# Two-layer modulated trunk: gated FFN, three-branch token mixer, gated FFN

A Trainium2 kernel in Tile, and a series of changes to it. Each change is traced through the code, then its result is given.

Each of two layers runs an FFN, a mixer (retention, gated recurrence and state-space scan) and a second FFN on 256 tokens of width 1024. Weight pieces are loaded by SP into `raw` tiles (`RB` = 3 slots), split into F32R high and low parts in `wh` and `wl` tiles (`HB` = 4 slots), and multiplied by `mm3` as three matmuls into PSUM. Between blocks of matmuls `slot()` converts and loads pieces, runs queued work and pops paced background items. Those items multiply `ada_w` by `cond`; `fin` then reduces each vector into a row of `modFM`, and `gate_row` stores gate rows in DRAM. The Python queues fix the order in which the code issues this work, while Tile supplies semaphores and gives tiles their slots.

## The inputs

The reference program's inputs, by name, type and shape:

~~~text
x: float32 [1, 256, 1024]
c: float32 [1, 1024]
positions: int32 [1, 256]
ada_w: float32 [2, 1024, 9216]
ada_b: float32 [2, 9216]
ln_g: float32 [2, 3, 1024]
ln_b: float32 [2, 3, 1024]
ffn1_w1: float32 [2, 1024, 2816]
ffn1_w3: float32 [2, 1024, 2816]
ffn1_w2: float32 [2, 2816, 1024]
mix_w_in: float32 [2, 1024, 2560]
conv_w: float32 [2, 4, 384]
conv_b: float32 [2, 384]
lru_wa: float32 [2, 6, 64, 64]
lru_ba: float32 [2, 384]
lru_wx: float32 [2, 6, 64, 64]
lru_bx: float32 [2, 384]
lru_lam: float32 [2, 384]
ret_gn_g: float32 [2, 384]
ret_gn_b: float32 [2, 384]
ssm_lam_re: float32 [2, 16, 64]
ssm_lam_im: float32 [2, 16, 64]
ssm_log_step: float32 [2, 16]
ssm_b_re: float32 [2, 16, 64, 16]
ssm_b_im: float32 [2, 16, 64, 16]
ssm_c_re: float32 [2, 16, 16, 64]
ssm_c_im: float32 [2, 16, 16, 64]
ssm_d: float32 [2, 256]
ssm_w_glu: float32 [2, 256, 256]
ssm_b_glu: float32 [2, 256]
mix_w_out: float32 [2, 1024, 1024]
ffn2_w1: float32 [2, 1024, 2816]
ffn2_w3: float32 [2, 1024, 2816]
ffn2_w2: float32 [2, 2816, 1024]
~~~

## The kernel

This version passes the check below. Parts that the changes do not touch are left out, as marked.

~~~python
import math
from contextlib import ExitStack
import concourse.bass as bass
import concourse.tile as tile
from concourse import mybir
from concourse._compat import with_exitstack
F32 = mybir.dt.float32
F32R = mybir.dt.float32r
I32 = mybir.dt.int32
AF = mybir.ActivationFunctionType
ALU = mybir.AluOpType
PSUM = bass.MemoryType.PSUM
L, D, T, FF = 2, 1024, 256, 2816
KD = D // 128
H, DH, CH = 6, 64, 128
ALPHA = (2.0 * L) ** 0.25
EPS = 1e-5
MAGIC = 1.5 * 2.0 ** 23
TWO_PI = 2.0 * math.pi
PI_IN = 3.1415925
C_ID, C_MASK, C_QD, C_KD, C_INV, C_END = 0, 128, 896, 1280, 1286, 1318
R_LNG, R_LNB, R_CW, R_CB, R_BA, R_BX, R_LAM = 0, 24, 48, 60, 63, 66, 69
R_SD, R_BG, R_LR, R_LI, R_LS, R_C = 72, 74, 76, 84, 96, 104
def _cw_parts():
    import numpy as np
    parts, rest = [], TWO_PI
    for _ in range(3):
        m, e = math.frexp(rest)
        p = math.floor(m * 2 ** 11) / 2 ** 11 * 2.0 ** e
        parts.append(p)
        rest -= p
    parts.append(float(np.float32(rest)))
    return parts
CW = _cw_parts()
def _consts():
# ... lines 36 to 48 left out
    c[:, C_INV:C_END] = (10000.0 ** (-(np.arange(half, dtype=np.float32) / np.float32(half)).astype(np.float64)))[None, :]
    return c
FFN_SLOTS = 21
HB = 4
RB = 3
@with_exitstack
def trunk_kernel(ctx: ExitStack, tc: tile.TileContext, a: dict, cst: bass.AP, out: bass.AP):
    nc = tc.nc
    V, S, G, PE, SP = nc.vector, nc.scalar, nc.gpsimd, nc.tensor, nc.sync
    cp = ctx.enter_context(tc.tile_pool(name="cp", bufs=1))
    wp = ctx.enter_context(tc.tile_pool(name="wp", bufs=HB))
    s4 = ctx.enter_context(tc.tile_pool(name="s4", bufs=15))
    s2 = ctx.enter_context(tc.tile_pool(name="s2", bufs=12))
    sm = ctx.enter_context(tc.tile_pool(name="sm", bufs=6))
    pr = ctx.enter_context(tc.tile_pool(name="pr", bufs=4, space=PSUM))
    py = ctx.enter_context(tc.tile_pool(name="py", bufs=2, space=PSUM))
    dp = ctx.enter_context(tc.tile_pool(name="dp", bufs=1, space=bass.MemoryType.DRAM))
    def t4(shape, name, dt=F32):
        return s4.tile(shape, dt, tag="s4", name=name)
    def t2(shape, name, dt=F32):
        return s2.tile(shape, dt, tag="s2", name=name)
    def small(shape, name):
        return sm.tile(shape, F32, tag="sm", name=name)
    def tiny(shape, name):
        return sm.tile(shape, F32, tag="ti", name=name, bufs=10)
    def bank(name):
        return pr.tile([128, 512], F32, tag="r", name=name)
    def acc2(name):
        return py.tile([128, 1024], F32, tag="y", name=name)
    cs = cp.tile([128, C_END], F32, name="cs")
    ident = cs[:, C_ID:C_ID + 128]
    cond = cp.tile([128, KD], F32, name="cond")
    hpi = cp.tile([128, 1], F32, name="hpi")
    mhalf = cp.tile([128, 6], F32, name="mhalf")
    PT = cp.tile([128, L, 128], F32, name="PT")
    abT = cp.tile([128, L, 72], F32, name="abT")
    x_res = cp.tile([128, 2, D], F32, name="x_res")
    xTh = cp.tile([128, 2, KD, 128], F32R, name="xTh")
    xTl = cp.tile([128, 2, KD, 128], F32R, name="xTl")
    modFM = cp.tile([128, L, 12, KD], F32, name="modFM")
    SB = cp.tile([128, L, 3, 2, KD], F32, name="SB")
    rc = cp.tile([128, 2, 32], F32, name="rc")
    rs = cp.tile([128, 2, 2, 32], F32, name="rs")
    sp8 = cp.tile([128, 2, L, 3], F32, name="sp8")
    ssmq = cp.tile([128, L, 8, 3], F32, name="ssmq")
    cs8 = cp.tile([128, 2, L, 8, 8], F32, name="cs8")
    gates = cp.tile([128, 2, 3, 128], F32, name="gates")
    glu = cp.tile([128, 2, 256], F32, name="glu")
    gn = cp.tile([128, 2, 384], F32, name="gn")
    BT = cp.tile([128, 2, 2, 128], F32, name="BT")
    CT = cp.tile([128, 3, 8, 2, 16], F32, name="CT")
    gtd = {}
    def fm(l, row, n):
        return PT[:, l, row:row + n]
    def reduce_turns(x, k, u):
        V.tensor_scalar(k, x, 1.0 / (TWO_PI * u), MAGIC, op0=ALU.mult, op1=ALU.add)
        V.tensor_scalar(k, k, MAGIC, None, op0=ALU.subtract)
        for p in CW:
            V.scalar_tensor_tensor(out=x, in0=k, scalar=-p * u, in1=x, op0=ALU.mult, op1=ALU.add)
    def clamp_pi(x):
        V.tensor_scalar(x, x, PI_IN, -PI_IN, op0=ALU.min, op1=ALU.max)
    def cosine(dst, tmp, x):
        S.activation(tmp, x, AF.Abs)
        S.activation(dst, tmp, AF.Sin, bias=hpi, scale=-1.0)
    class Piece:
        def __init__(self, shape, src, nm, lo_eng):
            self.raw = wp.tile([128, 2048], F32, tag="raw", name=nm, bufs=RB)
            self.shape, self.nm, self.lo_eng = shape, nm, lo_eng
            n = shape[0] * shape[1]
            SP.dma_start(self.raw[:, :n].rearrange("p (k f) -> p k f", k=shape[0]), src)
        def convert(self):
            n = self.shape[0] * self.shape[1]
            hi = wp.tile([128, 2048], F32R, tag="wh", name=self.nm + "h")
            lo = wp.tile([128, 2048], F32R, tag="wl", name=self.nm + "l")
            S.copy(hi[:, :n], self.raw[:, :n])
            self.lo_eng.tensor_tensor(lo[:, :n], self.raw[:, :n], hi[:, :n].bitcast(F32), op=ALU.subtract)
            self.hi = hi[:, :n].rearrange("p (k f) -> p k f", k=self.shape[0])
            self.lo = lo[:, :n].rearrange("p (k f) -> p k f", k=self.shape[0])
    descs = []
    def add_desc(shape, src, nm, eng=None):
        descs.append((shape, src, nm, eng or V))
    def rows_k(w, r0, r1, c0, c1):
        return w[r0:r1, c0:c1].rearrange("(k p) f -> p k f", p=128)
    def ffn_descs(l, s):
        w1, w3, w2 = [a[f"ffn{1 if s == 0 else 2}_{n}"][l] for n in ("w1", "w3", "w2")]
        for c in range(5):
            for w, nm in ((w1, "w1"), (w3, "w3")):
                if l == s == 0 and (c == 0 or (c == 1 and nm == "w1")):
                    continue
                for h in range(2):
                    add_desc([4, 512], rows_k(w, h * 512, h * 512 + 512, 512 * c, 512 * c + 512), f"{nm}{l}{s}{c}{h}",
                             G if c == 0 and nm == "w3" else None)
            if c:
                for i in range(2):
# ... lines 143 to 149 left out
    OUT_ORDER = [(0, 1), (6, 7), (2, 3), (4, 5)]
    def mixer_descs(l):
        win, wout = a["mix_w_in"][l], a["mix_w_out"][l]
        def cols(c0, nm, eng=None):
            add_desc([8, 256], rows_k(win, 0, D, c0, c0 + 256), f"{nm}{l}", eng)
# ... lines 155 to 163 left out
    for l in range(L):
        ffn_descs(l, 0)
        mixer_descs(l)
        ffn_descs(l, 2)
    st = {"next": 0, "live": 0, "ring": 0}
    loaded, ready = [], []
    def load_next():
        loaded.append(Piece(*descs[st["next"]]))
        st["next"] += 1
    def convert_next():
        if not loaded:
            load_next()
        ready.append(loaded.pop(0))
        ready[-1].convert()
        st["live"] += 1
    def pump():
        while len(loaded) + st["ring"] < RB and st["next"] < len(descs):
            load_next()
    def take():
        if not ready:
            convert_next()
        return ready.pop(0)
    def release(n=1):
        st["live"] -= n
    evq, postq, finq, bgq, adaq, lateq, stepq = [], [], [], [], [], [], []
    rate = [0.0, 0.0]
    def run(q):
        items, q[:] = list(q), []
        for f in items:
            f()
    def set_bg(items, slots, wait=0):
        bgq.extend(items)
        rate[0] = len(bgq) / slots
        rate[1] = -wait * rate[0]
    def room():
        return len(loaded) + st["ring"] < RB
    def slot():
        run(evq)
        while st["live"] < HB and loaded:
            convert_next()
        rate[1] += rate[0]
        run(lateq)
        run(adaq)
        if stepq:
            stepq.pop(0)()
        while rate[1] >= 1.0 and bgq and room():
            bgq.pop(0)()
            rate[1] -= 1.0
        pump()
    def flush_bg():
        while bgq:
            while not room():
                convert_next()
            bgq.pop(0)()
            run(adaq)
        run(adaq)
        run(lateq)
        while stepq:
            stepq.pop(0)()
    def mm3(o, lh, ll, rh, rl, start, stop):
        PE.matmul(o, lh, rh, start=start, stop=False)
        PE.matmul(o, lh, rl, start=False, stop=False)
        PE.matmul(o, ll, rh, start=False, stop=stop)
    def add_cond(acc, raw, kk, first, on_v):
        ck = cond[:, kk:kk + 1]
        if first:
            S.activation(acc, raw, AF.Identity, scale=ck)
        elif on_v:
            V.scalar_tensor_tensor(out=acc, in0=raw, scalar=ck, in1=acc, op0=ALU.mult, op1=ALU.add)
        else:
            S.activation(raw, raw, AF.Identity, scale=ck)
            G.tensor_tensor(acc, acc, raw, op=ALU.add)
    def ada_vec(l, j, ring=False, chain=False):
        box = {}
        def item(q):
            if ring:
                rr = wp.tile([128, 2048], F32, tag="raw", name=f"adar{l}_{j}_{q}", bufs=RB)
                rr = rr.rearrange("p (k f) -> p k f", k=2)
                SP.dma_start(rr, rows_k(a["ada_w"][l], q * 256, q * 256 + 256, j * D, (j + 1) * D))
                raws = [rr[:, k, :] for k in range(2)]
                st["ring"] += 1
            else:
                raws = [t4([128, D], f"adaw{l}_{j}_{2 * q + k}") for k in range(2)]
                for k in range(2):
                    kk = 2 * q + k
                    SP.dma_start(raws[k], a["ada_w"][l, kk * 128:(kk + 1) * 128, j * D:(j + 1) * D])
            adaq.append(lambda: part(q, raws))
        def part(q, raws):
            st["ring"] -= ring
            if q == 0:
                box["a"] = box["g"] = t4([128, D], f"ada{l}_{j}")
                if not chain:
                    box["g"] = t4([128, D], f"adg{l}_{j}")
            acc, acg = box["a"], box["g"]
            if q == 0:
                V.tensor_scalar(acc, raws[0], cond[:, 0:1], None, op0=ALU.mult)
            else:
                add_cond(acc, raws[0], 2 * q, False, True)
            add_cond(acg, raws[1], 2 * q + 1, q == 0 and not chain, False)
            if q == 3:
                (finq if chain else lateq).append(fin if chain else join)
        def join():
            G.tensor_tensor(box["a"], box["a"], box["g"], op=ALU.add)
            finq.append(fin)
        def fin():
            aa = box["a"]
            for h in range(2):
                ps = bank(f"adas{l}_{j}{h}")
                for k in range(4):
                    kk = 4 * h + k
                    PE.transpose(ps[:, k * 128:(k + 1) * 128], aa[:, kk * 128:(kk + 1) * 128], ident)
                V.tensor_reduce(modFM[:, l, j, 4 * h:4 * h + 4], ps.rearrange("p (k t) -> p k t", k=4),
                                axis=mybir.AxisListType.X, op=ALU.add)
            V.tensor_tensor(modFM[:, l, j, :], modFM[:, l, j, :], abT[:, l, 8 * j:8 * j + 8], op=ALU.add)
            if j % 3 == 2:
                finq.append(gate_row)
        def gate_row():
            pt = bank(f"gtt{l}_{j}")
            PE.transpose(pt[0:32, 0:128], modFM[:, l, j:j + 4, :].rearrange("p j k -> p (j k)"), ident)
            row = small([32, 128], f"gtr{l}_{j}")
            S.mul(row, pt[0:32, 0:128], 1.0 if j == 5 else 0.5)
            gtd[l, j // 3] = dp.tile([D], F32, name=f"gtd{l}_{j}")
            SP.dma_start(gtd[l, j // 3].rearrange("(k p) -> k p", p=128), row[0:8, :])
        return [lambda q=q: item(q) for q in range(4)]
    def ln_of(l, s):
        return (l, s - 1) if s else ((l - 1, 2) if l else None)
    def make_SB(l, s):
        sh, sc = modFM[:, l, 3 * s, :], modFM[:, l, 3 * s + 1, :]
# ... lines 292 to 296 left out
        else:
            pl, ps = prev
            V.tensor_tensor(Bo, So, fm(pl, R_LNB + 8 * ps, 8), op=ALU.mult)
            V.tensor_tensor(Bo, Bo, sh, op=ALU.add)
            V.tensor_tensor(So, So, fm(pl, R_LNG + 8 * ps, 8), op=ALU.mult)
    def scale_half(l, s, t, h, src, eng):
        m = t2([128, 4, 128], f"m{l}{s}{t}{h}")
# ... lines 304 to 314 left out
        else:
            S.copy(hi, m)
        return m
    def split_half(t, h, m):
        V.tensor_tensor(xTl[:, t, 4 * h:4 * h + 4, :], m, xTh[:, t, 4 * h:4 * h + 4, :].bitcast(F32), op=ALU.subtract)
    def to_features(l, s, t):
        pss = []
        for h in range(2):
            ps = bank(f"xt{l}{s}{t}{h}")
            for k in range(4):
                kk = 4 * h + k
                PE.transpose(ps[:, k * 128:(k + 1) * 128], x_res[:, t, kk * 128:(kk + 1) * 128], ident)
            pss.append(ps)
        ms = [scale_half(l, s, t, h, pss[h], (V, S)[h]) for h in range(2)]
        for h in range(2):
            split_half(t, h, ms[h])
    def bcast_row(src, nm):
        b = t4([128, D], nm)
        SP.dma_start(b, src.rearrange("(o f) -> o f", o=1).to_broadcast([128, D]))
        return b
    class End:
        def __init__(self, l, s, nxt):
            self.l, self.s, self.nxt = l, s, nxt
            self.gt = bcast_row(gtd[l, s], f"gt{l}{s}")
            self.g = bcast_row(a["ln_g"][l, s], f"lng{l}{s}")
            self.b = bcast_row(a["ln_b"][l, s], f"lnb{l}{s}")
# ... lines 341 to 364 left out
        def features(self, t):
            if self.nxt is None:
                return
            to_features(*self.nxt, t)
            xr = x_res[:, t, :]
            G.tensor_tensor(xr, xr, self.g, op=ALU.mult)
            G.tensor_tensor(xr, xr, self.b, op=ALU.add)
    def ffn(l, s, nxt, xT1, late, begin=None):
        widths = [512] * 5 + [256]
        y = []
        h1, h3, hb, sl, gT = {}, {}, {}, {}, {}
        def up(ps, t, p, ks, n):
            for k in ks:
                kk = k % p.hi.shape[1]
                mm3(ps[:, :n], xTh[:, t, k, :], xTl[:, t, k, :], p.hi[:, kk, :], p.lo[:, kk, :], k == 0, k == KD - 1)
        def silu(c, t):
            n = widths[c]
            sl[t] = t2([128, 512], f"sl{l}{s}{c}{t}")
            S.activation(sl[t][:, :n], h1[t][:, :n], AF.Silu)
        def gate(c, t):
            n = widths[c]
            g = sl[t]
            V.tensor_tensor(g[:, :n], h3[t][:, :n], g[:, :n], op=ALU.mult)
            postq.append(lambda: trans(c, t, g))
# ... lines 389 to 393 left out
            def evac():
                gh = t2([128, 512], f"gh{l}{s}{c}{t}", F32R)
                gl = t2([128, 512], f"gl{l}{s}{c}{t}", F32R)
                S.copy(gh[:, :n], ps[:, :n])
                V.tensor_tensor(gl[:, :n], ps[:, :n], gh[:, :n].bitcast(F32), op=ALU.subtract)
                gT[c, t] = (gh, gl)
# ... lines 400 to 513 left out
    def param_exps():
# ... lines 515 to 521 left out
        pb.update(e=e, dt=dt)
    def param_steps():
        lr, li = PT[:, :, R_LR:R_LR + 8], PT[:, :, R_LI:R_LI + 8]
        sh = [128, L, 8]
# ... lines 526 to 534 left out
        def angles2():
            ang = pb["ang"]
            reduce_turns(ang, pb["k"][:, 0:64 + 8 * L], 1.0)
            clamp_pi(ang)
# ... lines 539 to 590 left out
    def mix_params(l, P):
        box = {}
        def load():
# ... lines 594 to 606 left out
            for i, nm in enumerate(("ssm_c_re", "ssm_c_im")):
                cn = ld[:, 1 + i, :].rearrange("p (u d s) -> p u d s", u=2, d=2)
                src = a[nm][l].rearrange("(u g) h s -> (g h) u s", u=2)
                for d in range(2):
                    SP.dma_start(cn[:, :, d, :], src)
                box["c"].append(cn)
            box["E"] = [wk[:, i, :].rearrange("p (j g h) -> p j g h", g=2, h=16) for i in range(2)]
            box["p"] = [wk[:, 2 + i, :].rearrange("p (i j h) -> p i j h", i=2, h=16) for i in range(2)]
            for i in range(2):
                G.memset(box["E"][i], 0.0)
        def b_coef():
# ... lines 618 to 624 left out
            for par in range(2):
                ph = slice(par * 64, par * 64 + 64)
                V.tensor_tensor(box["E"][0][ph, :, par, :], pre[ph, 0], pim[ph, 1], op=ALU.subtract)
                V.tensor_tensor(box["E"][1][ph, :, par, :], pre[ph, 1], pim[ph, 0], op=ALU.add)
            finq.append(bc_trans)
        def bc_trans():
            for i in range(2):
                ps = bank(f"btp{l}{i}")
                for u in range(2):
                    PE.transpose(ps[:, u * 128:(u + 1) * 128],
                                 box["E"][i][:, 4 * u:4 * u + 4].rearrange("p j g h -> p (j g h)"), ident)
                S.copy(BT[:, i].rearrange("p u s -> p (u s)"), ps[:, 0:256])
            for i in range(2):
                ps = bank(f"ctp{l}{i}")
                for u in range(2):
                    PE.transpose(ps[:, u * 128:(u + 1) * 128], box["c"][i][:, u].rearrange("p d s -> p (d s)"), ident)
                pv = ps[:, 0:256].rearrange("p (j g h) -> p j g h", g=2, h=16)
                for par in range(2):
                    ph = slice(par * 64, par * 64 + 64)
# ... lines 644 to 648 left out
        def table_start():
            P.tcs = [t4([128, 8, 128], f"tc{l}"), t4([128, 8, 128], f"ts{l}")]
            G.memset(P.tcs[0][:, :, 0:1], 1.0)
            G.memset(P.tcs[1][:, :, 0:1], 0.0)
        def table_step(n):
            tcs = P.tcs
            m = 2 ** n
            cb = cs8[:, 0, l, :, n:n + 1].to_broadcast([128, 8, m])
            sb = cs8[:, 1, l, :, n:n + 1].to_broadcast([128, 8, m])
            c0, s0 = tcs[0][:, :, 0:m], tcs[1][:, :, 0:m]
            w = t2([128, 8, 64], f"tw{l}{n}")[:, :, 0:m]
            c1, s1 = tcs[0][:, :, m:2 * m], tcs[1][:, :, m:2 * m]
            G.tensor_tensor(c1, c0, cb, op=ALU.mult)
            G.tensor_tensor(w, s0, sb, op=ALU.mult)
            G.tensor_tensor(c1, c1, w, op=ALU.subtract)
            G.tensor_tensor(s1, s0, cb, op=ALU.mult)
            G.tensor_tensor(w, c0, sb, op=ALU.mult)
            G.tensor_tensor(s1, s1, w, op=ALU.add)
# ... lines 667 to 669 left out
            G.memset(mg[:, :, 0:1], 0.0)
            P.mg = mg
            P.mag = ssmq[:, l, :, 0:1]
            P.e128 = (cs8[:, 0, l, :, 7:8], cs8[:, 1, l, :, 7:8])
        def t_a():
            table_start()
            for n in range(5):
                table_step(n)
        return [load, b_coef, t_a, lambda: table_step(5), lambda: table_step(6), table_decay]
    def mixer(l, P, nxt, xT1, bg):
        qk = [t4([128, 12, 64], f"qk{l}{t}") for t in range(2)]
        zq = [None, None]
        def mm_t(o, t, p):
            for k in range(KD):
                mm3(o, xTh[:, t, k, :], xTl[:, t, k, :], p.hi[:, k, :], p.lo[:, k, :], k == 0, k == KD - 1)
        def mm_f(o, p, cc):
            w = slice(cc * 128, (cc + 1) * 128)
            for k in range(KD):
                mm3(o, p.hi[:, k, w], p.lo[:, k, w], xTh[:, :, k, :], xTl[:, :, k, :], k == 0, k == KD - 1)
        def rot(t, c):
            zc = zq[t][:, c * 384:c * 384 + 384].rearrange("p (h r i) -> p h r i", r=2, i=32)
            cb = rc[:, t, :].rearrange("p (a b i) -> p a b i", a=1, b=1).to_broadcast([128, 6, 2, 32])
            A = t2([128, 6, 2, 32], f"ra{l}{t}{c}")
            B = t2([128, 6, 2, 32], f"rb{l}{t}{c}")
            V.tensor_tensor(A, zc, cb, op=ALU.mult)
            for r in range(2):
                sb = rs[:, t, r, :].rearrange("p (a i) -> p a i", a=1).to_broadcast([128, 6, 32])
                V.tensor_tensor(B[:, :, r, :], zc[:, :, 1 - r, :], sb, op=ALU.mult)
            G.tensor_tensor(qk[t][:, 6 * c:6 * c + 6, :].rearrange("p h (r i) -> p h r i", r=2), A, B, op=ALU.add)
# ... lines 699 to 701 left out
        for i in range(3):
            mm_t(zq[0][:, i * 256:(i + 1) * 256], 0, p[i])
            if i == 1:
                xT1()
        run(postq)
        us = t2([128, 2, 256], f"uss{l}")
        bu = bank(f"us{l}")
        pu = take()
        for cc in range(2):
            mm_f(bu[:, cc * 256:(cc + 1) * 256], pu, cc)
        release()
        S.copy(us.rearrange("p u t -> p (u t)"), bu)
        for c in range(2):
            rot(0, c)
        set_bg(bg, 11)
        slot()
        zq[1] = acc2(f"zq{l}1")
        up = t4([128, 3, 259], f"up{l}")
        G.memset(up[:, :, 0:3], 0.0)
        gl = t4([128, 3, 256], f"glr{l}")
        uc = t4([128, 3, 256], f"uc{l}")
        tcv, tsv = P.tcs
        v = [[None] * 2 for i in range(2)]
        bl = [None] * 3
        def lru_in(i):
            bl[i] = bank(f"bl{l}{i}")
            p = take()
            for cc in range(2):
                mm_f(bl[i][:, cc * 256:(cc + 1) * 256], p, cc)
            release()
        def conv(j):
            S.activation(uc[:, j, :], up[:, j, 0:256], AF.Identity, bias=fm(l, R_CB + j, 1), scale=fm(l, R_CW + j, 1))
            for k in range(1, 4):
                V.scalar_tensor_tensor(out=uc[:, j, :], in0=up[:, j, k:k + 256], scalar=fm(l, R_CW + 3 * k + j, 1),
                                       in1=uc[:, j, :], op0=ALU.mult, op1=ALU.add)
        bb = [None] * 8
        def bu_mm(*js):
            for j in js:
                bb[j] = bank(f"bu{l}{j}")
                rr = slice(32 * (j % 4), 32 * (j % 4) + 32)
                for i in range(2):
                    PE.matmul(bb[j][:, i * 256:i * 256 + 256], BT[rr, i, j // 4, :], us[rr, j // 4, :])
# ... lines 744 to 756 left out
        def scan(u):
            js = slice(4 * u, 4 * u + 4)
            mg = P.mg[:, js, :].rearrange("p j t -> p (j t)")
            for ch in range(2):
                if ch:
                    wr, wi = v[u][0][:, 0, :, 127:128], v[u][1][:, 0, :, 127:128]
                    ec, es = P.e128[0][:, js], P.e128[1][:, js]
                    y1, y2 = tiny([128, 4, 1], f"cy1{l}{u}"), tiny([128, 4, 1], f"cy2{l}{u}")
                    for i, (p, pe, q, qe, op) in enumerate(((wr, ec, wi, es, ALU.subtract), (wr, es, wi, ec, ALU.add))):
                        V.tensor_tensor(y1, p, pe, op=ALU.mult)
                        V.tensor_tensor(y2, q, qe, op=ALU.mult)
                        V.tensor_tensor(y1, y1, y2, op=op)
                        V.tensor_tensor(y1, y1, P.mag[:, js], op=ALU.mult)
                        V.tensor_tensor(v[u][i][:, 1, :, 0:1], v[u][i][:, 1, :, 0:1], y1, op=ALU.add)
                for i in range(2):
                    vf = v[u][i][:, ch].rearrange("p j t -> p (j t)")
                    V.tensor_tensor_scan(vf, mg, vf, 0.0, op0=ALU.mult, op1=ALU.add)
        ybox = {}
        def y_part(u, ch):
            if not ybox:
                ybox["y"] = bank(f"yssm{l}")
            yps = ybox["y"]
            js = slice(4 * u, 4 * u + 4)
            for n, (i, tab, ci) in enumerate(((0, tcv, 0), (1, tsv, 1), (0, tsv, 2), (1, tcv, 2))):
                p = t2([128, 4, 128], f"pr{l}{ch}{u}{n}")
                V.tensor_tensor(p, v[u][i][:, ch], tab[:, js, :], op=ALU.mult)
                for jj in range(4):
                    PE.matmul(yps[32 * jj:32 * jj + 32, u * 256 + ch * 128:u * 256 + ch * 128 + 128],
                              CT[:, ci, 4 * u + jj].rearrange("p g h -> p (g h)"), p[:, jj, :],
                              start=(n == 0), stop=(n == 3))
        def zq1(i):
            mm_t(zq[1][:, i * 256:(i + 1) * 256], 1, p[i])
            release()
# ... lines 790 to 807 left out
        S.copy(gl[:, 0, :], bl[1][:, 256:512])
        for j in range(2):
            conv(j)
        bu_mm(6, 7)
        bu_rot(6, 7)
        conv(2)
        scan(0)
        slot()
        lru_in(2)
        S.activation(gl[:, 0, :], gl[:, 0, :], AF.Gelu_apprx_tanh)
        S.activation(gl[:, 1:3, :], bl[2].rearrange("p (u t) -> p u t", u=2), AF.Gelu_apprx_tanh)
        qT, kT, pm, gs, gb, vv = {}, {}, {}, {}, {}, {}
        qTd = t2([128, 384], f"qTd{l}")
        def ret_T(t):
            for w_, dst, nm in ((0, qT, "qT"), (1, kT, "kT")):
                tp = bank(f"qkt{l}{t}{w_}")
                for i in range(3):
                    PE.transpose(tp[:, i * 128:(i + 1) * 128],
                                 qk[t][:, 6 * w_ + 2 * i:6 * w_ + 2 * i + 2, :].rearrange("p h d -> p (h d)"), ident)
                dst[t] = t2([128, 384], f"{nm}{l}{t}")
                S.copy(dst[t], tp[:, 0:384])
                if t == 1 and w_ == 0:
                    V.tensor_tensor(qTd, tp[:, 0:384], cs[:, C_QD:C_KD], op=ALU.mult)
        def ret_scores(t):
            sc = acc2(f"sc{l}{t}")
            for h in range(H):
                ph = slice((h % 2) * 64, (h % 2) * 64 + 64)
                hc = slice((h // 2) * 128, (h // 2) * 128 + 128)
                sc0 = (h % 2) * 512 + (h // 2) * 128
                PE.matmul(sc[:, sc0:sc0 + 128], kT[t][ph, hc], qT[t][ph, hc])
            pm[t] = t4([128, 2, 384], f"pm{l}{t}")
            for rr in range(2):
                V.tensor_tensor(pm[t][:, rr, :], sc[:, rr * 512:rr * 512 + 384],
                                cs[:, C_MASK + rr * 384:C_MASK + rr * 384 + 384], op=ALU.mult)
# ... lines 842 to 861 left out
        release()
        av = t4([128, 3, 256], f"av{l}")
        for j in range(3):
            S.activation(av[:, j, :], r[:, j, :], AF.Exp, scale=sp8[:, 1, l, j:j + 1])
            S.activation(r[:, j, :], r[:, j, :], AF.Tanh, scale=sp8[:, 0, l, j:j + 1])
        V.tensor_tensor(iu, iu, uc, op=ALU.mult)
        S.activation(uc, av, AF.Square)
        V.scalar_tensor_tensor(out=r, in0=uc, scalar=1.0, in1=r, op0=ALU.add, op1=ALU.mult)
        S.activation(r, r, AF.Sqrt)
        G.memset(av[:, :, 0:1], 0.0)
        ret_scores(0)
        y_part(0, 1)
        ret_T(1)
        run(finq)
        slot()
        p = take()
        for t in range(2):
            mm_t(za[t][:, 256:512], t, p)
        release()
        for t in range(2):
            vv[t] = t2([128, 384], f"vv{l}{t}")
            gs[t] = t2([128, 384], f"gs{l}{t}")
            S.copy(vv[t], za[t][:, 0:384])
            S.activation(gs[t][:, 0:128], za[t][:, 384:512], AF.Silu)
        y_part(1, 0)
        ret_scores(1)
        V.tensor_tensor(iu, iu, r, op=ALU.mult)
        hs = r
        V.tensor_tensor_scan(hs.rearrange("p j t -> p (j t)"), av.rearrange("p j t -> p (j t)"),
                             iu.rearrange("p j t -> p (j t)"), 0.0, op0=ALU.mult, op1=ALU.add)
        V.tensor_tensor(hs, hs, gl, op=ALU.mult)
        def put(k0, nk, src, ts=range(2)):
            for t in ts:
                hi = xTh[:, t, k0:k0 + nk, :]
                sv = src[:, :, t * 128:(t + 1) * 128]
                S.copy(hi, sv)
                V.tensor_tensor(xTl[:, t, k0:k0 + nk, :], sv, hi.bitcast(F32), op=ALU.subtract)
# ... lines 899 to 908 left out
        def ret_out(t):
            o = bank(f"o{l}{t}")
            if t == 1:
                for i in range(3):
                    PE.matmul(o[:, i * 128:(i + 1) * 128], qTd[:, i * 128:(i + 1) * 128],
                              kv[:, i].rearrange("p r e -> p (r e)"), start=(i == 0), stop=False)
            for h in range(H):
                hd = slice(h * 64, (h + 1) * 64)
# ... lines 917 to 919 left out
        def gn_a(t):
            mu = tiny([128, 6, 1], f"mu{l}{t}")
            V.tensor_reduce(mu, ov[t], axis=mybir.AxisListType.X, op=ALU.add)
            V.tensor_scalar(mu, mu, 1.0 / 64.0, None, op0=ALU.mult)
            dv = dvs[t] = t2([128, 6, 64], f"dv{l}{t}")
            V.tensor_tensor(dv, ov[t], mu.to_broadcast([128, 6, 64]), op=ALU.subtract)
            sq = t2([128, 6, 64], f"sq{l}{t}")
            S.activation(sq, dv, AF.Square)
            var = vars_[t] = tiny([128, 6, 1], f"var{l}{t}")
            V.tensor_reduce(var, sq, axis=mybir.AxisListType.X, op=ALU.add)
            V.tensor_scalar(var, var, 1.0 / 64.0, EPS, op0=ALU.mult, op1=ALU.add)
            varf = var.rearrange("p h o -> p (h o)")
            G.tensor_tensor(varf, varf, mhalf, op=ALU.pow)
        def gn_b(t):
            dv, var = dvs[t], vars_[t]
            V.tensor_tensor(dv, dv, var.to_broadcast([128, 6, 64]), op=ALU.mult)
            dvf = dv.rearrange("p h d -> p (h d)")
            G.tensor_tensor(dvf, dvf, gn[:, 0, :], op=ALU.mult)
            G.tensor_tensor(dvf, dvf, gn[:, 1, :], op=ALU.add)
# ... lines 939 to 951 left out
        for u in range(2):
            V.scalar_tensor_tensor(out=ys[:, u, :], in0=us[:, u, :], scalar=fm(l, R_SD + u, 1),
                                   in1=ybox["y"][:, u * 256:(u + 1) * 256], op0=ALU.mult, op1=ALU.add)
        S.activation(ys, ys, AF.Gelu_apprx_tanh)
        ret_out(1)
        gn_b(0)
        slot()
        gn_a(1)
        gn_b(1)
        run(finq)
        zb = [bank(f"zb{l}{t}") for t in range(2)]
        p = take()
        for t in range(2):
            mm_t(zb[t][:, 0:256], t, p)
        release()
        put(0, 3, hs)
        gps = bank(f"glups{l}")
        for o in range(2):
            for k in range(2):
# ... lines 971 to 981 left out
        put(6, 2, sg)
        end = End(l, 1, nxt)
        y = [acc2(f"ym{l}{t}") for t in range(2)]
        def outp(t, p, n, first, last):
            for i, k in enumerate(OUT_ORDER[n]):
                for h in range(2):
                    hs_ = slice(h * 512, (h + 1) * 512)
                    mm3(y[t][:, hs_], xTh[:, t, k, :], xTl[:, t, k, :], p.hi[:, i, hs_], p.lo[:, i, hs_],
                        first and i == 0, last and i == 1)
        p = take()
        for t in range(2):
            outp(t, p, 0, True, False)
            ret_put(t)
        release()
        slot()
        q = [take() for _ in range(3)]
        for i in range(3):
            outp(0, q[i], i + 1, False, i == 2)
        end.norm(0, y[0])
        for i in range(3):
            slot()
            outp(1, q[i], i + 1, False, i == 2)
            release()
            if i == 0:
                flush_bg()
                run(finq)
                make_SB(l, 2)
            if i == 1:
                end.features(0)
        end.norm(1, y[1])
        return lambda: end.features(1)
    row_tiles = {}
    def param_loads():
        r = row_tiles["r"] = t4([128, L, 128], "rows")
        ls = row_tiles["ls"] = tiny([128, L, 2, 1], "lsrow")
        G.memset(r, 0.0)
        todo = []
        for row, nm, n in ((R_LNG, "ln_g", 24), (R_LNB, "ln_b", 24), (R_CW, "conv_w", 12)):
            todo.append((r[row:row + n, :, :], a[nm].rearrange("l s (k p) -> (s k) l p", p=128)))
        for row, nm, n in ((R_CB, "conv_b", 3), (R_BA, "lru_ba", 3), (R_BX, "lru_bx", 3), (R_LAM, "lru_lam", 3),
                           (R_SD, "ssm_d", 2), (R_BG, "ssm_b_glu", 2)):
            todo.append((r[row:row + n, :, :], a[nm].rearrange("l (k p) -> k l p", p=128)))
        for row, nm in ((R_LR, "ssm_lam_re"), (R_LI, "ssm_lam_im")):
            todo.append((r[row:row + 8, :, :], a[nm].rearrange("l (j g) s -> j l (g s)", g=2)))
        pb["posi"] = sm.tile([128, 2, 1], I32, tag="posi", name="posi", bufs=1)
        todo.append((pb["posi"], a["positions"].rearrange("b (t p o) -> p (b t) o", p=128, o=1)))
        todo.append((ls[R_LS:R_LS + 8], a["ssm_log_step"].rearrange("l (j g o) -> j l g o", g=2, o=1)))
        return [lambda o=o, i=i: SP.dma_start(o, i) for o, i in todo]
    def param_transposes(pt):
        r, ls = row_tiles["r"], row_tiles["ls"]
        V.tensor_copy(r[R_LS:R_LS + 8].rearrange("j l (g s) -> j l g s", g=2),
                      ls[R_LS:R_LS + 8].to_broadcast([8, L, 2, 64]))
        for l in range(L):
            PE.transpose(pt[:, l * 128:(l + 1) * 128], r[:, l, :], ident)
        S.copy(PT.rearrange("p l r -> p (l r)"), pt[:, 0:L * 128])
    def ada_bias_load():
        r = row_tiles["a"] = t4([128, L, 128], "arows")
        G.memset(r, 0.0)
        SP.dma_start(r[0:72, :, :], a["ada_b"].rearrange("l (k p) -> k l p", p=128))
    def ada_bias_transpose():
        pt = bank("pta")
        for l in range(L):
            PE.transpose(pt[:, l * 128:(l + 1) * 128], row_tiles["a"][:, l, :], ident)
        S.copy(abT, pt[:, 0:L * 128].rearrange("p (l r) -> p l r", l=L)[:, :, 0:72])
    SECTIONS = [(0, 2), (2, 2), (4, 2), (6, 2)]
    G_SHARE = [4, 5, 5, 5]
    class StartPiece:
        def __init__(self, nm, nk, srcs):
            self.nm, self.nk = nm, nk
            self.raw = wp.tile([128, 2048], F32, tag="raw", name=nm, bufs=RB)
            self.hi = wp.tile([128, 2048], F32R, tag="wh", name=nm + "h")
            self.lo = wp.tile([128, 2048], F32R, tag="wl", name=nm + "l")
            for i, src in enumerate(srcs):
                SP.dma_start(self.part(self.raw, i), src)
        def part(self, x, i):
            n = self.nk * 512
            return x[:, i * n:(i + 1) * n].rearrange("p (k f) -> p k f", k=self.nk)
        def convert(self, i, eng):
            raw, hi, lo = [self.part(x, i) for x in (self.raw, self.hi, self.lo)]
            S.copy(hi, raw)
            eng.tensor_tensor(lo, raw, hi.bitcast(F32), op=ALU.subtract)
    def begin(hs):
# ... lines 1064 to 1096 left out
        def ada_g(n):
            raws, _, _, _, acg = secs[n]
            for kk in range(G_SHARE[n]):
                add_cond(acg, raws[kk], kk, kk == 0, False)
# ... lines 1101 to 1103 left out
        for n, (k0, nk) in enumerate(SECTIONS):
# ... lines 1105 to 1120 left out
            def x_trans(t):
                xt.append(acc2(f"xt{t}"))
                for k in range(KD):
                    PE.transpose(xt[t][:, k * 128:(k + 1) * 128], x_res[:, t, k * 128:(k + 1) * 128], ident)
            if n == 0:
                x_trans(0)
                S.copy(xs[0], xt[0])
                ps = bank("adas0")
            else:
                ps = acc2(f"adas{n}")
            for j in range(2):
                for k in range(nk):
                    src = acg if j == 0 and G_SHARE[n] == 8 else acc[:, j, :]
                    PE.transpose(ps[:, (j * nk + k) * 128:(j * nk + k + 1) * 128], src[:, k * 128:(k + 1) * 128], ident)
            if n == 0:
                x_trans(1)
            else:
                products(2, 1)
            p0.convert(0, G)
            if 0 < n < len(SECTIONS) - 1:
                ada_g(n + 1)
            if n == 0:
                S.copy(xs[1], xt[1])
                ha = acc2("h1001")
                hs[2].update({t: ha[:, t * 512:(t + 1) * 512] for t in range(2)})
                hs[0].update({t: bank(f"h1000{t}") for t in range(2)})
                hs[1].update({t: bank(f"h3000{t}") for t in range(2)})
            mo = modFM[:, 0, 0:2, k0:k0 + nk]
            V.tensor_reduce(mo, ps[:, 0:2 * nf].rearrange("p (j k t) -> p j k t", j=2, k=nk),
                            axis=mybir.AxisListType.X, op=ALU.add)
            V.tensor_tensor(mo, mo, abT[:, 0, 0:16].rearrange("p (j k) -> p j k", j=2)[:, :, k0:k0 + nk], op=ALU.add)
            V.tensor_scalar(SB[:, 0, 0, 0, k0:k0 + nk], modFM[:, 0, 1, k0:k0 + nk], 1.0, None, op0=ALU.add)
            ms = []
            for t in range(2):
# ... lines 1155 to 1162 left out
                (S.copy if t else V.tensor_copy)(xTh[:, t, k0:k0 + nk, :], m)
                ms.append(m)
            for t in range(2):
                sec = (slice(None), t, slice(k0, k0 + nk))
                V.tensor_tensor(xTl[sec], ms[t], xTh[sec].bitcast(F32), op=ALU.subtract)
            p0.convert(1, V)
            p1.convert(0, G)
            if n == 0:
                ada_g(1)
            if n == len(SECTIONS) - 1:
                for _ in range(2):
                    load_next()
            def products(i0, ni, n=n, k0=k0, nk=nk, p0=p0, p1=p1):
                for t in range(2):
                    for i in range(i0, i0 + ni):
                        p, pi = ((p0, 0), (p0, 1), (p1, 0))[i]
                        hi, lo = p.part(p.hi, pi), p.part(p.lo, pi)
                        for k in range(nk):
                            kk = k0 + k
                            mm3(hs[i][t], xTh[:, t, kk, :], xTl[:, t, kk, :], hi[:, k, :], lo[:, k, :],
                                kk == 0, kk == KD - 1)
            products(0, 2)
            if n == len(SECTIONS) - 2:
                param_transposes(ps[:, 512:1024])
                param_exps()
            if n == 0:
                G.memset(modFM[:, :, 2:12, :], 0.0)
                G.memset(gates, 0.0)
                G.memset(CT, 0.0)
        products(2, 1)
        for _ in range(2):
            convert_next()
        SP.dma_start(cs[:, C_MASK:C_END], cst[:, C_MASK:C_END])
    if True:
        Ps = [MixParams() for _ in range(L)]
        def ada(*mods, **kw):
            return [f for l, j in mods for f in ada_vec(l, j, **kw)]
        def ffn_late(*todo):
            def f():
                run(finq)
                for x in todo:
                    make_SB(*x)
            return f
        nxt_feat = None
        for l in range(L):
            mp = mix_params(l, Ps[l])
            if l == 0:
                ps = param_steps()
                stepq.extend(ps[:3] + [mp[0]] + ps[3:5] + [lambda: None] + mp[1:3] + [ps[5]] + mp[3:])
            else:
                stepq.extend(mp)
            set_bg(ada((l, 2), (l, 3), (l, 4)), 17, 1 if l == 0 else 0)
            nxt_feat = ffn(l, 0, (l, 1), nxt_feat, ffn_late((l, 1)), None if l else begin)
            nxt_feat = mixer(l, Ps[l], (l, 2), nxt_feat, ada((l, 5), (l, 6), (l, 7), ring=True, chain=True))
            set_bg(ada((l, 8), *([(1, 0), (1, 1)] if l == 0 else [])), 17 if l == 0 else 10)
            nxt_feat = ffn(l, 2, (l + 1, 0) if l + 1 < L else None, nxt_feat, ffn_late(*([(1, 0)] if l == 0 else [])))
_INS = ['x', 'c', 'positions', 'ada_w', 'ada_b', 'ln_g', 'ln_b', 'ffn1_w1', 'ffn1_w3', 'ffn1_w2',
        'mix_w_in', 'conv_w', 'conv_b', 'lru_wa', 'lru_ba', 'lru_wx', 'lru_bx', 'lru_lam',
        'ret_gn_g', 'ret_gn_b', 'ssm_lam_re', 'ssm_lam_im', 'ssm_log_step', 'ssm_b_re', 'ssm_b_im',
        'ssm_c_re', 'ssm_c_im', 'ssm_d', 'ssm_w_glu', 'ssm_b_glu', 'mix_w_out',
        'ffn2_w1', 'ffn2_w3', 'ffn2_w2']
def kernel(**inputs):
    import numpy as np
    import concourse.bacc as bacc
    from concourse.bass_utils import run_bass_kernel_spmd
    nc = bacc.Bacc("TRN2", target_bir_lowering=False, num_devices=1, dynamic_dma_scratch_size=1024)
    arrays, aps = {}, {}
    for name in _INS:
        v = np.ascontiguousarray(inputs[name])
        arrays[f"in_{name}_dram"] = v
        aps[name] = nc.dram_tensor(f"in_{name}_dram", v.shape, mybir.dt.from_np(v.dtype), kind="ExternalInput").ap()
    c = _consts()
    arrays["in_cst_dram"] = c
    cst = nc.dram_tensor("in_cst_dram", c.shape, F32, kind="ExternalInput").ap()
    out = nc.dram_tensor("out_0_dram", (1, T, D), F32, kind="ExternalOutput").ap()
    with tile.TileContext(nc) as tc:
        trunk_kernel(tc, aps, cst, out)
    r = run_bass_kernel_spmd(nc, [arrays], core_ids=[0])
    return r.results[0]["out_0_dram"]
~~~

## The check

Each version is built for the chip and then run in the instruction-level simulator with its race detector on. The run must end, and the outputs must be finite and agree with the reference within bounds. A version can fail by a data race (a PSUM bank conflict among them), a semaphore race, a deadlock, NaN or inf, wrong values, a read of memory that it has not written, or a refusal by the build. The simulator fills memory that was never written with NaN and refuses most reads of bytes that still belong to an earlier tile. Tile gives a tile its slot at its first write; tiles of one tag take their slots in the order in which the code first writes them, while other ready work may be reordered; a deadlock over slots is found when the kernel is built.

## Change 1, to the kernel above

~~~diff
--- before.py
+++ after.py
@@ -57,9 +57,9 @@
     V, S, G, PE, SP = nc.vector, nc.scalar, nc.gpsimd, nc.tensor, nc.sync
     cp = ctx.enter_context(tc.tile_pool(name="cp", bufs=1))
     wp = ctx.enter_context(tc.tile_pool(name="wp", bufs=HB))
-    s4 = ctx.enter_context(tc.tile_pool(name="s4", bufs=15))
+    s4 = ctx.enter_context(tc.tile_pool(name="s4", bufs=13))
     s2 = ctx.enter_context(tc.tile_pool(name="s2", bufs=12))
-    sm = ctx.enter_context(tc.tile_pool(name="sm", bufs=6))
+    sm = ctx.enter_context(tc.tile_pool(name="sm", bufs=8))
     pr = ctx.enter_context(tc.tile_pool(name="pr", bufs=4, space=PSUM))
     py = ctx.enter_context(tc.tile_pool(name="py", bufs=2, space=PSUM))
     dp = ctx.enter_context(tc.tile_pool(name="dp", bufs=1, space=bass.MemoryType.DRAM))
@@ -185,7 +185,7 @@
         return ready.pop(0)
     def release(n=1):
         st["live"] -= n
-    evq, postq, finq, bgq, adaq, lateq, stepq = [], [], [], [], [], [], []
+    evq, postq, finq, bgq, adaq, lateq = [], [], [], [], [], []
     rate = [0.0, 0.0]
     def run(q):
         items, q[:] = list(q), []
@@ -204,8 +204,6 @@
         rate[1] += rate[0]
         run(lateq)
         run(adaq)
-        if stepq:
-            stepq.pop(0)()
         while rate[1] >= 1.0 and bgq and room():
             bgq.pop(0)()
             rate[1] -= 1.0
@@ -218,8 +216,6 @@
             run(adaq)
         run(adaq)
         run(lateq)
-        while stepq:
-            stepq.pop(0)()
     def mm3(o, lh, ll, rh, rl, start, stop):
         PE.matmul(o, lh, rh, start=start, stop=False)
         PE.matmul(o, lh, rl, start=False, stop=False)
@@ -233,7 +229,7 @@
         else:
             S.activation(raw, raw, AF.Identity, scale=ck)
             G.tensor_tensor(acc, acc, raw, op=ALU.add)
-    def ada_vec(l, j, ring=False, chain=False):
+    def ada_vec(l, j, ring=False):
         box = {}
         def item(q):
             if ring:
@@ -252,16 +248,16 @@
             st["ring"] -= ring
             if q == 0:
                 box["a"] = box["g"] = t4([128, D], f"ada{l}_{j}")
-                if not chain:
+                if not ring:
                     box["g"] = t4([128, D], f"adg{l}_{j}")
             acc, acg = box["a"], box["g"]
             if q == 0:
                 V.tensor_scalar(acc, raws[0], cond[:, 0:1], None, op0=ALU.mult)
             else:
                 add_cond(acc, raws[0], 2 * q, False, True)
-            add_cond(acg, raws[1], 2 * q + 1, q == 0 and not chain, False)
+            add_cond(acg, raws[1], 2 * q + 1, q == 0 and not ring, False)
             if q == 3:
-                (finq if chain else lateq).append(fin if chain else join)
+                (finq if ring else lateq).append(fin if ring else join)
         def join():
             G.tensor_tensor(box["a"], box["a"], box["g"], op=ALU.add)
             finq.append(fin)
@@ -676,7 +672,7 @@
             for n in range(5):
                 table_step(n)
         return [load, b_coef, t_a, lambda: table_step(5), lambda: table_step(6), table_decay]
-    def mixer(l, P, nxt, xT1, bg):
+    def mixer(l, P, nxt, xT1, bg1, bg2):
         qk = [t4([128, 12, 64], f"qk{l}{t}") for t in range(2)]
         zq = [None, None]
         def mm_t(o, t, p):
@@ -713,7 +709,7 @@
         S.copy(us.rearrange("p u t -> p (u t)"), bu)
         for c in range(2):
             rot(0, c)
-        set_bg(bg, 11)
+        set_bg(bg1, len(bg1))
         slot()
         zq[1] = acc2(f"zq{l}1")
         up = t4([128, 3, 259], f"up{l}")
@@ -814,6 +810,8 @@
         scan(0)
         slot()
         lru_in(2)
+        flush_bg()
+        run(finq)
         S.activation(gl[:, 0, :], gl[:, 0, :], AF.Gelu_apprx_tanh)
         S.activation(gl[:, 1:3, :], bl[2].rearrange("p (u t) -> p u t", u=2), AF.Gelu_apprx_tanh)
         qT, kT, pm, gs, gb, vv = {}, {}, {}, {}, {}, {}
@@ -871,8 +869,8 @@
         G.memset(av[:, :, 0:1], 0.0)
         ret_scores(0)
         y_part(0, 1)
+        run(finq)
         ret_T(1)
-        run(finq)
         slot()
         p = take()
         for t in range(2):
@@ -1193,10 +1191,12 @@
         for _ in range(2):
             convert_next()
         SP.dma_start(cs[:, C_MASK:C_END], cst[:, C_MASK:C_END])
-    if True:
+    with tc.manual_schedule():
         Ps = [MixParams() for _ in range(L)]
-        def ada(*mods, **kw):
-            return [f for l, j in mods for f in ada_vec(l, j, **kw)]
+        def ada(*mods, ring=False):
+            return [f for l, j in mods for f in ada_vec(l, j, ring=ring)]
+        def attach(items, extra):
+            return [(lambda f=f, g=extra.get(i): (f(), g and g())) for i, f in enumerate(items)]
         def ffn_late(*todo):
             def f():
                 run(finq)
@@ -1207,15 +1207,23 @@
         for l in range(L):
             mp = mix_params(l, Ps[l])
             if l == 0:
-                ps = param_steps()
-                stepq.extend(ps[:3] + [mp[0]] + ps[3:5] + [lambda: None] + mp[1:3] + [ps[5]] + mp[3:])
+                av = ada((0, 2), (0, 3), (0, 4), (0, 6))
+                extra = dict(enumerate(param_steps()))
+                extra.update({6: mp[0], 9: mp[1], 10: mp[2], 11: mp[3], 13: mp[4], 14: mp[5]})
+                bg = attach(av, extra)
             else:
-                stepq.extend(mp)
-            set_bg(ada((l, 2), (l, 3), (l, 4)), 17, 1 if l == 0 else 0)
+                bg = attach(ada((1, 3), (1, 4), (1, 6), (1, 7)), {2: mp[0], 4: mp[1], 6: mp[2], 8: mp[3], 10: mp[4], 12: mp[5]})
+            set_bg(bg, *((FFN_SLOTS - 2, 2) if l == 0 else (FFN_SLOTS,)))
             nxt_feat = ffn(l, 0, (l, 1), nxt_feat, ffn_late((l, 1)), None if l else begin)
-            nxt_feat = mixer(l, Ps[l], (l, 2), nxt_feat, ada((l, 5), (l, 6), (l, 7), ring=True, chain=True))
-            set_bg(ada((l, 8), *([(1, 0), (1, 1)] if l == 0 else [])), 17 if l == 0 else 10)
-            nxt_feat = ffn(l, 2, (l + 1, 0) if l + 1 < L else None, nxt_feat, ffn_late(*([(1, 0)] if l == 0 else [])))
+            nxt_feat = mixer(l, Ps[l], (l, 2), nxt_feat, ada((l, 5), ring=True),
+                             ada((0, 7), ring=True) if l == 0 else [])
+            if l == 0:
+                bg = ada((0, 8), (1, 0), (1, 1), (1, 2))
+                todo = [(1, 0)]
+            else:
+                bg, todo = ada((1, 8)), []
+            set_bg(bg, FFN_SLOTS if l == 0 else 10)
+            nxt_feat = ffn(l, 2, (l + 1, 0) if l + 1 < L else None, nxt_feat, ffn_late(*todo))
 _INS = ['x', 'c', 'positions', 'ada_w', 'ada_b', 'ln_g', 'ln_b', 'ffn1_w1', 'ffn1_w3', 'ffn1_w2',
         'mix_w_in', 'conv_w', 'conv_b', 'lru_wa', 'lru_ba', 'lru_wx', 'lru_bx', 'lru_lam',
         'ret_gn_g', 'ret_gn_b', 'ssm_lam_re', 'ssm_lam_im', 'ssm_log_step', 'ssm_b_re', 'ssm_b_im',
~~~

The change drops `stepq` and `chain`, attaches parameter steps to background items, redistributes the `ada` vectors, resizes `s4` and `sm`, and puts the layer loop under `tc.manual_schedule()`. Two things are to be checked: whether every `ada` item handed to `mixer` as `bg1` or `bg2` runs before `make_SB(l, 2)` reads `modFM`, and whether thirteen `s4` slots suffice for the tiles live together.

`bg2` is a name that the diff introduces, and it adds it only in `def mixer(l, P, nxt, xT1, bg1, bg2):`. The unchanged lines come from a mixer that knows only `bg`. `set_bg(bg1, len(bg1))` queues the four items of `(l, 5)`. For layer 0 the caller passes `ada((0, 7), ring=True)` as `bg2`, four lambdas that are never called. No DMA fetches that block of `ada_w`, no `part` accumulates it, and no `fin` writes `modFM[:, 0, 7, :]` or adds `abT[:, 0, 56:64]`.

Row 7 therefore keeps the zeros of `G.memset(modFM[:, :, 2:12, :], 0.0)`. The `flush_bg()` and `run(finq)` ahead of `make_SB(l, 2)` hold nothing for it. With `s` = 2, `sc` is `modFM[:, l, 3 * s + 1, :]`, which is row 7.

The printed lines give the mixer, under tag `s4`, two `qk`, two tables, `up`, `gl`, `uc`, `av`, two `pm`, one ring accumulator and the three rows of `End`; how many are live together also depends on left-out lines, so the count stays open here. A shortage there would stop the build and could not alter a number. Layer 0's second FFN is modulated with a zero scale row, so the output is finite and wrong.

Verdict: it gives wrong values.

Result: the version gave wrong values.

~~~text
output 0 (1, 256, 1024): relative error 2.714e-02 (under 2e-2 is asked for); farthest at (0, 16, 122): 0.6801643371582031 for 0.9500106573104858
~~~

## Change 2, to the kernel above

This one passes the check and is taken as given; later changes start from it.

~~~diff
--- before.py
+++ after.py
@@ -57,9 +57,9 @@
     V, S, G, PE, SP = nc.vector, nc.scalar, nc.gpsimd, nc.tensor, nc.sync
     cp = ctx.enter_context(tc.tile_pool(name="cp", bufs=1))
     wp = ctx.enter_context(tc.tile_pool(name="wp", bufs=HB))
-    s4 = ctx.enter_context(tc.tile_pool(name="s4", bufs=15))
+    s4 = ctx.enter_context(tc.tile_pool(name="s4", bufs=13))
     s2 = ctx.enter_context(tc.tile_pool(name="s2", bufs=12))
-    sm = ctx.enter_context(tc.tile_pool(name="sm", bufs=6))
+    sm = ctx.enter_context(tc.tile_pool(name="sm", bufs=8))
     pr = ctx.enter_context(tc.tile_pool(name="pr", bufs=4, space=PSUM))
     py = ctx.enter_context(tc.tile_pool(name="py", bufs=2, space=PSUM))
     dp = ctx.enter_context(tc.tile_pool(name="dp", bufs=1, space=bass.MemoryType.DRAM))
@@ -218,8 +218,6 @@
             run(adaq)
         run(adaq)
         run(lateq)
-        while stepq:
-            stepq.pop(0)()
     def mm3(o, lh, ll, rh, rl, start, stop):
         PE.matmul(o, lh, rh, start=start, stop=False)
         PE.matmul(o, lh, rl, start=False, stop=False)
@@ -233,7 +231,7 @@
         else:
             S.activation(raw, raw, AF.Identity, scale=ck)
             G.tensor_tensor(acc, acc, raw, op=ALU.add)
-    def ada_vec(l, j, ring=False, chain=False):
+    def ada_vec(l, j, ring=False):
         box = {}
         def item(q):
             if ring:
@@ -252,16 +250,16 @@
             st["ring"] -= ring
             if q == 0:
                 box["a"] = box["g"] = t4([128, D], f"ada{l}_{j}")
-                if not chain:
+                if not ring:
                     box["g"] = t4([128, D], f"adg{l}_{j}")
             acc, acg = box["a"], box["g"]
             if q == 0:
                 V.tensor_scalar(acc, raws[0], cond[:, 0:1], None, op0=ALU.mult)
             else:
                 add_cond(acc, raws[0], 2 * q, False, True)
-            add_cond(acg, raws[1], 2 * q + 1, q == 0 and not chain, False)
+            add_cond(acg, raws[1], 2 * q + 1, q == 0 and not ring, False)
             if q == 3:
-                (finq if chain else lateq).append(fin if chain else join)
+                (finq if ring else lateq).append(fin if ring else join)
         def join():
             G.tensor_tensor(box["a"], box["a"], box["g"], op=ALU.add)
             finq.append(fin)
@@ -676,7 +674,7 @@
             for n in range(5):
                 table_step(n)
         return [load, b_coef, t_a, lambda: table_step(5), lambda: table_step(6), table_decay]
-    def mixer(l, P, nxt, xT1, bg):
+    def mixer(l, P, nxt, xT1, bg1, bg2):
         qk = [t4([128, 12, 64], f"qk{l}{t}") for t in range(2)]
         zq = [None, None]
         def mm_t(o, t, p):
@@ -713,7 +711,7 @@
         S.copy(us.rearrange("p u t -> p (u t)"), bu)
         for c in range(2):
             rot(0, c)
-        set_bg(bg, 11)
+        set_bg(bg1, len(bg1))
         slot()
         zq[1] = acc2(f"zq{l}1")
         up = t4([128, 3, 259], f"up{l}")
@@ -814,6 +812,8 @@
         scan(0)
         slot()
         lru_in(2)
+        flush_bg()
+        run(finq)
         S.activation(gl[:, 0, :], gl[:, 0, :], AF.Gelu_apprx_tanh)
         S.activation(gl[:, 1:3, :], bl[2].rearrange("p (u t) -> p u t", u=2), AF.Gelu_apprx_tanh)
         qT, kT, pm, gs, gb, vv = {}, {}, {}, {}, {}, {}
@@ -871,8 +871,8 @@
         G.memset(av[:, :, 0:1], 0.0)
         ret_scores(0)
         y_part(0, 1)
+        run(finq)
         ret_T(1)
-        run(finq)
         slot()
         p = take()
         for t in range(2):
@@ -885,6 +885,7 @@
             S.activation(gs[t][:, 0:128], za[t][:, 384:512], AF.Silu)
         y_part(1, 0)
         ret_scores(1)
+        set_bg(bg2, 2)
         V.tensor_tensor(iu, iu, r, op=ALU.mult)
         hs = r
         V.tensor_tensor_scan(hs.rearrange("p j t -> p (j t)"), av.rearrange("p j t -> p (j t)"),
@@ -958,7 +959,6 @@
         slot()
         gn_a(1)
         gn_b(1)
-        run(finq)
         zb = [bank(f"zb{l}{t}") for t in range(2)]
         p = take()
         for t in range(2):
@@ -1193,10 +1193,12 @@
         for _ in range(2):
             convert_next()
         SP.dma_start(cs[:, C_MASK:C_END], cst[:, C_MASK:C_END])
-    if True:
+    with tc.manual_schedule():
         Ps = [MixParams() for _ in range(L)]
-        def ada(*mods, **kw):
-            return [f for l, j in mods for f in ada_vec(l, j, **kw)]
+        def ada(*mods, ring=False):
+            return [f for l, j in mods for f in ada_vec(l, j, ring=ring)]
+        def attach(items, extra):
+            return [(lambda f=f, g=extra.get(i): (f(), g and g())) for i, f in enumerate(items)]
         def ffn_late(*todo):
             def f():
                 run(finq)
@@ -1207,15 +1209,23 @@
         for l in range(L):
             mp = mix_params(l, Ps[l])
             if l == 0:
-                ps = param_steps()
-                stepq.extend(ps[:3] + [mp[0]] + ps[3:5] + [lambda: None] + mp[1:3] + [ps[5]] + mp[3:])
+                av = ada((0, 2), (0, 3), (0, 4), (0, 6))
+                extra = dict(enumerate(param_steps()))
+                extra.update({6: mp[0], 9: mp[1], 10: mp[2], 11: mp[3], 13: mp[4], 14: mp[5]})
+                bg = attach(av, extra)
             else:
-                stepq.extend(mp)
-            set_bg(ada((l, 2), (l, 3), (l, 4)), 17, 1 if l == 0 else 0)
+                bg = attach(ada((1, 3), (1, 4), (1, 6), (1, 7)), {2: mp[0], 4: mp[1], 6: mp[2], 8: mp[3], 10: mp[4], 12: mp[5]})
+            set_bg(bg, *((FFN_SLOTS - 2, 2) if l == 0 else (FFN_SLOTS,)))
             nxt_feat = ffn(l, 0, (l, 1), nxt_feat, ffn_late((l, 1)), None if l else begin)
-            nxt_feat = mixer(l, Ps[l], (l, 2), nxt_feat, ada((l, 5), (l, 6), (l, 7), ring=True, chain=True))
-            set_bg(ada((l, 8), *([(1, 0), (1, 1)] if l == 0 else [])), 17 if l == 0 else 10)
-            nxt_feat = ffn(l, 2, (l + 1, 0) if l + 1 < L else None, nxt_feat, ffn_late(*([(1, 0)] if l == 0 else [])))
+            nxt_feat = mixer(l, Ps[l], (l, 2), nxt_feat, ada((l, 5), ring=True),
+                             ada((0, 7), ring=True) if l == 0 else [])
+            if l == 0:
+                bg = ada((0, 8), (1, 0), (1, 1), (1, 2))
+                todo = [(1, 0)]
+            else:
+                bg, todo = ada((1, 8)), []
+            set_bg(bg, FFN_SLOTS if l == 0 else 10)
+            nxt_feat = ffn(l, 2, (l + 1, 0) if l + 1 < L else None, nxt_feat, ffn_late(*todo))
 _INS = ['x', 'c', 'positions', 'ada_w', 'ada_b', 'ln_g', 'ln_b', 'ffn1_w1', 'ffn1_w3', 'ffn1_w2',
         'mix_w_in', 'conv_w', 'conv_b', 'lru_wa', 'lru_ba', 'lru_wx', 'lru_bx', 'lru_lam',
         'ret_gn_g', 'ret_gn_b', 'ssm_lam_re', 'ssm_lam_im', 'ssm_log_step', 'ssm_b_re', 'ssm_b_im',
~~~

## Change 3, on top of change 2

~~~diff
--- before.py
+++ after.py
@@ -177,6 +177,8 @@
         ready[-1].convert()
         st["live"] += 1
     def pump():
+        while st["live"] < HB and loaded:
+            convert_next()
         while len(loaded) + st["ring"] < RB and st["next"] < len(descs):
             load_next()
     def take():
@@ -185,7 +187,7 @@
         return ready.pop(0)
     def release(n=1):
         st["live"] -= n
-    evq, postq, finq, bgq, adaq, lateq, stepq = [], [], [], [], [], [], []
+    evq, postq, finq, bgq, adaq, lateq = [], [], [], [], [], []
     rate = [0.0, 0.0]
     def run(q):
         items, q[:] = list(q), []
@@ -195,25 +197,17 @@
         bgq.extend(items)
         rate[0] = len(bgq) / slots
         rate[1] = -wait * rate[0]
-    def room():
-        return len(loaded) + st["ring"] < RB
     def slot():
         run(evq)
-        while st["live"] < HB and loaded:
-            convert_next()
+        pump()
         rate[1] += rate[0]
         run(lateq)
         run(adaq)
-        if stepq:
-            stepq.pop(0)()
-        while rate[1] >= 1.0 and bgq and room():
+        while rate[1] >= 1.0 and bgq:
             bgq.pop(0)()
             rate[1] -= 1.0
-        pump()
     def flush_bg():
         while bgq:
-            while not room():
-                convert_next()
             bgq.pop(0)()
             run(adaq)
         run(adaq)
@@ -239,15 +233,16 @@
                 rr = rr.rearrange("p (k f) -> p k f", k=2)
                 SP.dma_start(rr, rows_k(a["ada_w"][l], q * 256, q * 256 + 256, j * D, (j + 1) * D))
                 raws = [rr[:, k, :] for k in range(2)]
-                st["ring"] += 1
             else:
                 raws = [t4([128, D], f"adaw{l}_{j}_{2 * q + k}") for k in range(2)]
                 for k in range(2):
                     kk = 2 * q + k
                     SP.dma_start(raws[k], a["ada_w"][l, kk * 128:(kk + 1) * 128, j * D:(j + 1) * D])
-            adaq.append(lambda: part(q, raws))
+            if ring:
+                part(q, raws)
+            else:
+                adaq.append(lambda: part(q, raws))
         def part(q, raws):
-            st["ring"] -= ring
             if q == 0:
                 box["a"] = box["g"] = t4([128, D], f"ada{l}_{j}")
                 if not ring:
~~~

The change moves conversion into `pump`, calls it before background items, removes `room` and the `st["ring"]` updates, and runs ring parts directly after their DMA. Two things are to be checked: whether each ring `raw` tile can get one of the `RB` slots without a conversion issued later, and whether live `wh` and `wl` tiles stay within `HB`.

`st["ring"]` now stays 0, so the load loop of `pump` leaves three unconverted pieces in `loaded`. Tag `raw` has `bufs=RB`, three slots, and those pieces hold all of them. `slot()` pops background items after `pump()`. `set_bg(bg1, len(bg1))` makes the rate at least 1.0, so the mixer's slots reach the item q = 0 of `(0, 5)`. Its `adar` tile is a fourth `raw` tile, and its `SP.dma_start` waits until `convert` has read a loaded piece.

`item` calls `part(q, raws)` at once. With `ring` set, `add_cond` puts `S.activation(raw, raw, AF.Identity, scale=ck)` on ScalarE, which needs that DMA's data. Every loaded piece's `S.copy(hi[:, :n], self.raw[:, :n])` is issued later in the code. The loop is under `tc.manual_schedule()`, read here by its name as keeping the code's order on each engine, and the Trainium skill's PSUM page calls ScalarE's queue strict FIFO. The DMA waits for a slot, the slot for the copy, the copy for the activation, and the activation for the DMA.

Conversions in `pump` run only while `st["live"] < HB`, so they keep to the four `wh` and `wl` slots. The build ends in a deadlock over `raw`.

Verdict: it deadlocks.

Result: the version deadlocked.

~~~text
DeadlockException: Deadlock detected!
Tile adar0_5_0_2226 (needed by I-2227, InstDMACopy from kernel.py::234) is waiting for a slot of tag 'raw' of pool 'wp' (bufs=3); all of that tag's slots are held by wl10_2021, wl20_2056, wv00_2224.
Tile bl00_2381 (needed by I-2382, InstMatmult from kernel.py::216) is waiting for a slot of tag 'r' of pool 'pr' (bufs=4); all of that tag's slots are held by bu00_2261, bu01_2264, bu02_2316, bu03_2319.
If the tiles on a line above must be live at the same time, raise bufs= for their tag or give some of them another tag.
  line 1243, in kernel: with tile.TileContext(nc) as tc:
~~~

## Change 4, on top of change 2

~~~diff
--- before.py
+++ after.py
@@ -177,6 +177,8 @@
         ready[-1].convert()
         st["live"] += 1
     def pump():
+        while st["live"] < HB and loaded:
+            convert_next()
         while len(loaded) + st["ring"] < RB and st["next"] < len(descs):
             load_next()
     def take():
@@ -185,7 +187,7 @@
         return ready.pop(0)
     def release(n=1):
         st["live"] -= n
-    evq, postq, finq, bgq, adaq, lateq, stepq = [], [], [], [], [], [], []
+    evq, postq, finq, bgq, adaq, lateq = [], [], [], [], [], []
     rate = [0.0, 0.0]
     def run(q):
         items, q[:] = list(q), []
@@ -195,25 +197,17 @@
         bgq.extend(items)
         rate[0] = len(bgq) / slots
         rate[1] = -wait * rate[0]
-    def room():
-        return len(loaded) + st["ring"] < RB
     def slot():
         run(evq)
-        while st["live"] < HB and loaded:
-            convert_next()
+        pump()
         rate[1] += rate[0]
         run(lateq)
         run(adaq)
-        if stepq:
-            stepq.pop(0)()
-        while rate[1] >= 1.0 and bgq and room():
+        while rate[1] >= 1.0 and bgq:
             bgq.pop(0)()
             rate[1] -= 1.0
-        pump()
     def flush_bg():
         while bgq:
-            while not room():
-                convert_next()
             bgq.pop(0)()
             run(adaq)
         run(adaq)
@@ -245,9 +239,11 @@
                 for k in range(2):
                     kk = 2 * q + k
                     SP.dma_start(raws[k], a["ada_w"][l, kk * 128:(kk + 1) * 128, j * D:(j + 1) * D])
-            adaq.append(lambda: part(q, raws))
+            if ring:
+                part(q, raws)
+            else:
+                adaq.append(lambda: part(q, raws))
         def part(q, raws):
-            st["ring"] -= ring
             if q == 0:
                 box["a"] = box["g"] = t4([128, D], f"ada{l}_{j}")
                 if not ring:
~~~

The change moves conversion into `pump`, calls it before background items, removes `room`, runs ring parts directly, and keeps the increment of `st["ring"]` without the decrement. Two things are to be checked: whether `take` still obtains every weight piece in order as `st["ring"]` grows, and whether each ring `raw` tile gets a slot without depending on a conversion issued after its `part`.

Each ring item runs `st["ring"] += 1`, and no line subtracts any more. After three ring items the test `len(loaded) + st["ring"] < RB` is false even with `loaded` empty, so `pump` stops loading. `take()` with an empty `ready` still calls `convert_next`, whose `if not loaded: load_next()` fetches `descs[st["next"]]`. Pieces are appended and popped in index order, so every piece arrives in order, only without prefetch.

At the first ring item, q = 0 of `(0, 5)`, `st["ring"]` is still 0. The `pump()` earlier in that `slot()` has filled `loaded` to three, and these unconverted pieces hold all three `raw` slots. The item's `adar` tile is a fourth, so its `SP.dma_start` waits for one of them to be converted.

`part` follows at once and issues `S.activation(raw, raw, AF.Identity, scale=ck)` on that tile. The `S.copy` that begins any loaded piece's conversion comes later in the code. Under `tc.manual_schedule()` it stands behind that activation in ScalarE's queue, strict FIFO by the Trainium skill's PSUM page. DMA, slot, copy and activation wait in a ring, and the build deadlocks.

Verdict: it deadlocks.

Result: the version deadlocked.

~~~text
DeadlockException: Deadlock detected!
Tile adar0_5_0_2226 (needed by I-2227, InstDMACopy from kernel.py::234) is waiting for a slot of tag 'raw' of pool 'wp' (bufs=3); all of that tag's slots are held by wl10_2021, wl20_2056, wv00_2224.
Tile bl00_2377 (needed by I-2378, InstMatmult from kernel.py::216) is waiting for a slot of tag 'r' of pool 'pr' (bufs=4); all of that tag's slots are held by bu00_2261, bu01_2264, bu02_2314, bu03_2317.
If the tiles on a line above must be live at the same time, raise bufs= for their tag or give some of them another tag.
  line 1244, in kernel: with tile.TileContext(nc) as tc:
~~~
